# A change to a kernel

A Trainium2 kernel in raw Bass. Each change is traced through the code before it is run; then its result is given, and at the end why.

## The inputs

From the reference program:

~~~python
D_MODEL = 1024
BATCH = 1
SEQ = 256
DEPTH = 2
DEC_BATCH = 8
DEC_SEQ = 8
PAST_LEN = 2048
PAGE_SIZE = 128
ROPE_THETA = 500000.0
RMS_EPS = 1e-6
Q_BLOCK = 128
D_FF = 2816
H_A = 8
DH_A = 64
W_A = H_A * DH_A
LORA_W = 32
LORA_A = 32
LORA_G = 96
GN_EPS = 64e-5
A_COLS = 3 * W_A + LORA_W + LORA_A + LORA_G
H_B = 8
DH_B = 64
W_B = H_B * DH_B
DILATED_GROUPS = ((128, 1), (512, 4), (2048, 16))
N_GROUPS_B = len(DILATED_GROUPS)
WIN_MAX = max(w for w, _ in DILATED_GROUPS)
ROT_B = DH_B // 4
B_COLS = (N_GROUPS_B + 2) * W_B
H_C = 8
DNOPE = 64
DROPE = 32
DV = 64
Q_LORA = 384
KV_LORA = 256
W_C = H_C * DV
C_COLS = Q_LORA + KV_LORA + DROPE
N_BRANCH = 3
GATE_COLS = N_BRANCH * D_MODEL
IN_COLS = A_COLS + B_COLS + C_COLS + GATE_COLS
kernel_name = 'hybrid_rwkv7_dilated_mla_decode_step'
~~~

The reference program's inputs, by name, type and shape:

~~~text
x_prompt: float32 [1, 256, 1024]
x_sample: float32 [8, 8, 1024]
cache_mla_ckv: float32 [2, 160, 128, 256]
cache_mla_krope: float32 [2, 160, 128, 32]
cache_swa_k: float32 [2, 8, 2048, 8, 64]
cache_swa_v: float32 [2, 8, 2048, 8, 64]
state_rwkv_wkv: float32 [2, 8, 8, 64, 64]
state_rwkv_shift: float32 [2, 8, 1696]
page_table: int32 [8, 16]
w_in: float32 [2, 1024, 8000]
b_gate: float32 [2, 3072]
w_branch_a: float32 [2, 512, 1024]
w_branch_b: float32 [2, 512, 1024]
w_branch_c: float32 [2, 512, 1024]
w_out: float32 [2, 1024, 1024]
a_mu: float32 [2, 1696]
a_w0: float32 [2, 512]
a_w2: float32 [2, 32, 512]
a_a0: float32 [2, 512]
a_a2: float32 [2, 32, 512]
a_g2: float32 [2, 96, 512]
a_kk: float32 [2, 512]
a_ka: float32 [2, 512]
a_rk: float32 [2, 8, 64]
a_ln_w: float32 [2, 512]
a_ln_b: float32 [2, 512]
c_q_norm: float32 [2, 384]
c_q_up: float32 [2, 384, 768]
c_kv_norm: float32 [2, 256]
c_kv_up: float32 [2, 256, 1024]
f1_wg: float32 [2, 1024, 2816]
f1_wu: float32 [2, 1024, 2816]
f1_wd: float32 [2, 2816, 1024]
f2_wg: float32 [2, 1024, 2816]
f2_wu: float32 [2, 1024, 2816]
f2_wd: float32 [2, 2816, 1024]
n_f1_pre: float32 [2, 1024]
n_f1_post: float32 [2, 1024]
n_mix_pre: float32 [2, 1024]
n_mix_post: float32 [2, 1024]
n_f2_pre: float32 [2, 1024]
n_f2_post: float32 [2, 1024]
~~~

## The kernel

This version passes the check below. Parts that the changes do not touch are left out, as marked.

~~~python
from contextlib import ExitStack
import numpy as np
import concourse.bass as bass
from concourse import mybir
F32 = mybir.dt.float32
I32 = mybir.dt.int32
ALU = mybir.AluOpType
ACT = mybir.ActivationFunctionType
AX = mybir.AxisListType.X
P = 128
D_MODEL, DEPTH, D_FF = 1024, 2, 2816
SEQ, NB, TS, PAST, PAGE, N_POOL = 256, 8, 8, 2048, 128, 160
NS = NB * TS
T = SEQ + NS
KD, KF = D_MODEL // P, D_FF // P
H, DH = 8, 64
W_A = H * DH
A_COLS, B_COLS, C_COLS = 3 * W_A + 160, 5 * W_A, 672
Q_LORA, KV_LORA, DROPE, DNOPE = 384, 256, 32, 64
# ... lines 20 to 28 left out
SW_PARTS = (4, 4, 2)
# ... lines 30 to 49 left out
def constants():
    c = np.zeros((P, NCONST), np.float32)
    def put(name, a):
        at, w = CONST[name]
# ... lines 54 to 71 left out
    both = lambda a: np.concatenate([a, a]) * 1.0
# ... lines 73 to 106 left out
    for g, (w, d) in enumerate(GROUPS_B):
        ok = (jq >= n) & ((jq - n) % d == 0)
        m[:, SW_OWN + g * TS:SW_OWN + (g + 1) * TS] = np.where(ok, 0.0, NEG)
# ... lines 110 to 128 left out
    for i in range(40):
        depth = KD if i // 8 % 2 == 0 else 4
        if step < depth:
            return i, step, depth
        step -= depth
    return 40, 0, KD
# ... lines 135 to 140 stand in the diff
DEAL_AT["heads"] = DEAL_AT["units"] + 6 * DEAL_UNIT + DEAL_ROPE
DEAL_AT["ml"] = DEAL_AT["heads"] + 8 * DEAL_HEAD + 2
def complete(steps, kind):
    return sum(tile_of(i)[0] == kind for i in range(dealt(min(steps, N_DEAL))[0]))
SWK, SWV = SW_TILES * W_A, SW_TILES * W_A
def weight_units(io):
# ... lines 147 to 160 left out
    for n, br in enumerate("abc"):
        for u in (2 * n, 2 * n + 1):
            out.append((("pg", u), [cols(io["w_in"], KD, CG + 512 * u, CG + 512 * u + 512)]))
        out.append((("br", br), [cols(io["w_branch_" + br], 4, 0, D_MODEL)]))
# ... lines 165 to 169 left out
    slot, last, before, turn = [], {}, [], 0
# ... lines 171 to 177 left out
        elif name[0] in ("br", "wo"):
# ... lines 179 to 197 left out
def build(nc, io):
    SCB, SCC = DH ** -0.5, (DNOPE + DROPE) ** -0.5
    with ExitStack() as ctx:
# ... lines 201 to 213 left out
        gc = cut_(ys, 0, KD, T)
        ya, yb, yc = [v.rearrange("p (k t) -> p k t", k=4) for v in (ya, yb, yc_flat)]
        lora = sb("lora", 2 * W_A)
        sml = sb("sml", 16)
# ... lines 218 to 223 left out
        ps = ctx.enter_context(nc.psum_tensor("ps", [P, 8, 512], F32))
# ... lines 225 to 229 left out
        def cut(buf, at, a, b, rows=P):
# ... lines 231 to 258 left out
        PBc = cut(reg, 0, 3, C_COLS)
# ... lines 260 to 279 left out
        kvup = [reg[:, 6624:6624 + 1024], lora[:, :]]
# ... lines 281 to 284 left out
        ckvT = cut(reg, 16448, 3, T)
        rt2 = big[:, 2560:2560 + 512]
        olT = reg[:, 7648:7648 + 1024].rearrange("p (c h t) -> p c h t", c=2, h=H)
        QRz = reg[:, 2016:2016 + 2048].rearrange("p (i b n) -> p i b n", i=4, b=NB)
        PnL = ring[0:NS, 11928:11928 + NS]
        PTl = ring[0:NS, 11992:11992 + NS]
        Pown = ring[0:NS, 12056:12056 + TS]
        kr_at = [(big, 3072, big, 5120, big, 7168), (ring, 0, ring, 2048, ring, 4096), (reg, 8672, reg, 10720, reg, 12768), (reg, 13280, ring, 9088, ring, 11136)]
        KRc = [[cut(b0, at0, 8, KV_LORA), cut(b1, at1, 8, KV_LORA)] for b0, at0, b1, at1, _, _ in kr_at]
        KRr = [buf[:, at:at + 512] for _, _, _, _, buf, at in kr_at]
        QL = reg[:, 15328:15328 + 1024].rearrange("p (c b n) -> p c b n", c=2, b=NB)
        KTl = [buf[:, at:at + 2048].rearrange("p (s c k) -> p s c k", s=2, c=2) for buf, at in ((big, 0), (ring, 4608))]
        KRT = [ring[:, 6656 + 512 * i:7168 + 512 * i] for i in range(2)]
        Pl = big[:, 2048:2048 + 1024]
# ... lines 299 to 306 left out
        s_kr = [sem(f"pages_in_{i}") for i in range(4)]
# ... lines 308 to 310 left out
        S = {n: sem(n) for n in STEPS}
        per_layer = [s_dve, s_par, s_sml, s_out, s_state, s_wkv, s_shin, s_shout] + s_vw + s_kw + s_slot + list(S.values())
        units = weight_units(io)
        slot_of, before = weight_slots(units)
        uidx = {name: i for i, (name, _) in enumerate(units)}
        def landed(name):
            i = uidx[name]
            return s_slot[slot_of[i]], 16 * sum(len(units[j][1]) for j in range(i + 1) if slot_of[j] == slot_of[i])
# ... lines 319 to 325 left out
        def wslot(name, k, n, at=0):
            o = slot_of[uidx[name]] * SLOT + at
            return ring[:, o:o + k * n].rearrange("p (k n) -> p k n", k=k)
        def latent_out(e):
            return (S["lt_dve"], e // 2 + 1) if e % 2 else (S["lt_act"], e // 2 + 1)
        def evicted(n, e):
            b, a = n // 2, n % 2
            i = e - 9 * b - 4 * a - 1
            return KRT[b % 2] if i < 0 else KTl[n % 2][:, i % 2, i // 2, :]
# ... lines 335 to 348 left out
        def window(cache, l, b, part):
            src = lay(cache, l)[:, b].rearrange("a (p r) n -> p (a r) n", r=16)
# ... lines 351 to 361 left out
        def values(sp, l, b):
            if b >= 2:
                sp.wait_ge(S["sw_pv"], b - 1)
            for i, n in enumerate(SW_PARTS):
                dst = Vw[b % 2][:, 4 * i:4 * i + n, :]
                if i == 2:
                    dst = ring[:, 5120 * (b % 2) + 4096:5120 * (b % 2) + 5120]
                sp.dma_start(dst, window(io["cache_swa_v"], l, b, i)).then_inc(s_vw[b % 2], 16)
# ... lines 370 to 383 left out
        def attention_rest(sp, l):
# ... lines 385 to 388 left out
            def query_up(i):
                src = lay(io["c_q_up"], l)[:, i // 2 * P:i // 2 * P + P, i % 2 * 384:i % 2 * 384 + 384]
# ... lines 391 to 459 left out
        def _(pool):
            with pool.Fori(0, DEPTH) as l:
# ... lines 462 to 464 left out
                for b in range(NB):
                    for n in ("k", "v"):
# ... lines 467 to 470 left out
                        src = lay(io["cache_swa_" + n], l)[:, b, TS:PAST].rearrange("a r n -> (a r n)")
# ... lines 472 to 475 left out
                for b in range(NB):
# ... lines 477 to 485 left out
                    src = io["cache_mla_krope"].rearrange("l n (s r) c -> (l n s) (r c)", s=8)
                    pool.indirect_dma_start(out=KRr[b % 4], out_offset=None, in_=src, in_offset=rows_of(0)).then_inc(s_kr[b % 4], 16)
                    src = io["cache_mla_ckv"].rearrange("l n (s r) c -> (l n s) (r c)", s=16)
# ... lines 489 to 493 left out
        def _(pe):
            pe.wait_ge(s_once, ONCE)
            def mm(out, lhsT, rhs, first=True, last=True):
                return pe.matmul(out, lhsT, rhs, start=first, stop=last, skip_group_check=True)
            def tr(out, in_, rows=P):
                return pe.transpose(out, in_, ident[0:rows, 0:rows])
# ... lines 500 to 565 left out
                        u = ("br", "ab"[tile // 8])
# ... lines 567 to 727 left out
            def outputs(g):
                t, bank, i = chunk(g), 5 if g == 4 else 4, g % 2
# ... lines 730 to 774 left out
            def prompt(base, scores, rows, count, cap):
                def values(n):
                    hd, r0 = n % H, 64 * (n % 2)
                    pe.wait_ge(S["prompt_pt"], base + n + 1)
                    if n >= 2:
                        pe.wait_ge(S["prompt_y"], base + n - 1)
                    for i in range(n // H + 1):
                        q = mm(ps[r0:r0 + 64, 5, P * (n % 2):P * (n % 2) + P], rows[:, i, hd * 64:hd * 64 + 64], PTp[n % 2][:, i, :], i == 0, i == n // H)
                    q.then_inc(S["prompt_o"], 1)
# ... lines 784 to 797 left out
            def sw_prompt():
                pe.wait_ge(S["qk_ev"], 16)
                pe.wait_ge(S["roots"], ROOTS["y"])
                def scores(n):
                    t, hd = n // H, n % H
                    r0 = 64 * (hd % 2)
                    if n >= 2:
                        pe.wait_ge(S["prompt_s"], n - 1)
                    for g in range(3):
                        col = (n % 2) * 1024 + g * 256
                        o = ps[:, col // 512, col % 512:col % 512 + (t + 1) * P]
                        q = mm(o, qT[r0:r0 + 64, 4 * g + hd // 2, t * P:t * P + P], kT[r0:r0 + 64, hd // 2, 0:(t + 1) * P])
                    q.then_inc(S["prompt_mm"], 1)
                prompt(0, scores, PBv, DEAL_SW, DEAL_AT["lat"])
            def sw_sample():
# ... lines 813 to 818 left out
                q.then_inc(S["ckvT"], 1)
                def transposes(n):
                    b, part = n // 3, n % 3
                    pe.wait_ge(s_kw[part], 16 * (b + 1))
                    for c in range(4):
                        if c >= 2:
                            pe.wait_ge(S["kt_act"], 3 * n + c - 1)
                        elif n:
                            pe.wait_ge(S["kt_act" if c == 0 else "kt_dve"], 3 * n if c == 0 else n)
                        for t in range(SW_PARTS[part]):
                            q = tr(ps[:, 4 + c % 2, t * P:t * P + P], Kw[:, 4 * part + t, c * P:c * P + P])
                        q.then_inc(S["kt_T"], 1)
                def scores(n):
                    b, part = n // 3, n % 3
                    if n == 0:
                        pe.wait_ge(S["ckvT_ev"], 1)
                    if part == 0 and b:
                        pe.wait_ge(S["sw_masked"], b)
                    pe.wait_ge(S["kt_act"], 3 * n + 3)
                    pe.wait_ge(S["kt_dve"], n + 1)
                    kt, nt = KTw[n % 2], SW_PARTS[part]
                    tail = lambda c, a: kt[:, c, 0:nt * P].rearrange("p (t k) -> p t k", t=nt)[:, :, a:P]
                    o = lambda c, bank, at, w: ps[32 * c:32 * c + 2 * TS, bank, at:at + w]
                    if part < 2:
                        for c in range(4):
                            mm(o(c, part, 0, 512), Qbd[:, b, 2, c, :], kt[:, c, :])
                        for c in range(4):
                            mm(o(c, 2, P * part, P), Qbd[:, b, 1, c, :], tail(c, 96))
                        for c in range(4):
                            q = mm(o(c, 3, 32 * part, 32), Qbd[:, b, 0, c, :], tail(c, 120))
                    else:
                        for c in range(4):
                            mm(o(c, 2, 2 * P, 2 * P), Qbd[:, b, 1, c, :], kt[:, c, 0:2 * P])
                        for c in range(4):
                            mm(o(c, 3, 64, 64), Qbd[:, b, 0, c, :], tail(c, 96))
                        for g in range(3):
                            for c in range(4):
                                q = mm(o(c, 3, P + g * TS, TS), Qbd[:, b, g, c, :], kT[:, c, SEQ + TS * b:SEQ + TS * b + TS])
                    q.then_inc(S["sw_mm"], 1)
                def shares(b, r):
                    if r == 0:
                        pe.wait_ge(S["sw_p"], b + 1)
                        if b:
                            pe.wait_ge(S["sw_pt"], 3 * b)
                    elif r == 1:
                        if b:
                            pe.wait_ge(S["sws_done"], b)
                    else:
                        pe.wait_ge(S["sw_pt"], 3 * b + 1)
                    for t in range(4 * r, min(4 * r + 4, SW_TILES)):
                        at = t * P if t < 8 else SW_G1 + 2 * P + (t - 8) * P
                        q = tr(ps[:, 6 + r % 2, (t % 4) * P:(t % 4) * P + P], Sw[b % 2][:, at:at + P])
                    if r == 2:
                        q = tr(ps[0:NS, 6, 2 * P:3 * P], PnF)
                    q.then_inc(S["sw_PT"], 1)
                def values(b):
                    pe.wait_ge(S["sw_pt"], 3 * b + 3)
                    pe.wait_ge(s_vw[b % 2], 48 * (b // 2 + 1))
                    o = lambda c: ps[32 * c:32 * c + 2 * TS, 7, 0:P]
                    for t in range(SW_TILES):
                        for c in range(4):
                            mm(o(c), PTw[:, t, 32 * c:32 * c + 2 * TS], Vw[b % 2][:, t, c * P:c * P + P], t == 0, False)
                    for c in range(4):
                        q = mm(o(c), PTn[:, 32 * c:32 * c + 2 * TS], PBv[0:NS, 2, c * P:c * P + P], False, True)
                    q.then_inc(S["sw_pv"], 1)
                def by_channel(b):
                    pe.wait_ge(S["sw_own"], b + 1)
                    tr(ps[:, 7, P:2 * P], Ow).then_inc(S["sw_y"], 1)
                transposes(0)
                for n in range(3 * NB + 6):
                    b, part = n // 3, n % 3
# ... lines 890 to 902 left out
            def latent_prep():
# ... lines 904 to 937 left out
                for hd in range(H):
                    for c in range(2):
                        q = tr(ps[:, 1 + hd // 2, (hd % 2) * 256 + c * P:(hd % 2) * 256 + c * P + P], kvup[c][:, hd * P:hd * P + P])
# ... lines 941 to 943 left out
                for hd in range(H):
                    if hd >= 2:
                        pe.wait_ge(S["qcT_ev"], hd - 1)
                    for i, t0, rows in TOK_TILES:
                        q = tr(ps[0:96, (5, 0)[hd % 2], t0:t0 + rows], qrow[0:rows, i, hd * 96:hd * 96 + 96], rows)
# ... lines 949 to 952 left out
                for hd in range(H):
                    for c in range(2):
                        q = mm(ps[:, 1 + c, NS * hd:NS * hd + NS], kvT[:, hd, c * P:c * P + P], qcT[0:64, hd, SEQ:T])
                q.then_inc(S["ql"], 1)
                deal(2)
            def ml_prompt():
                pe.wait_ge(S["kv_ev"], 3)
                pe.wait_ge(S["prep_ev"], 2)
                pe.wait_ge(S["ql_ev"], 1)
                def scores(n):
                    t, hd = n // H, n % H
                    if n >= 2:
                        pe.wait_ge(S["prompt_s"], 2 * H + n - 1)
# ... lines 966 to 971 stand in the diff
                pe.wait_ge(S["gate"], 24)
                pe.wait_ge(S["br_ev"], 2 * KD)
# ... lines 974 to 1020 stand in the diff
                        pe.wait_ge(S["ml_p"], b + 1)
                    if b or r:
                        pe.wait_ge(S["ml_pt"], 2 * b + r)
                    for u in range(4):
# ... lines 1025 to 1072 stand in the diff
                    u = ("wo", m // 4)
                    pe.wait_ge(*landed(u))
                    if m >= 4:
                        pe.wait_ge(S["down_y"], DOWN0["mix"] + m - 3)
                    w = wslot(u, KD, 512)
                    for k in range(KD):
# ... lines 1079 to 1099 left out
        def _(act):
            act.wait_ge(s_once, ONCE)
            def root(tag, v, src, eps=None):
                act.activation(v, src, ACT.Ln, **({} if eps is None else {"bias": C("eps")[:, eps:eps + 1]})).then_inc(S["logs"], 1)
                act.wait_ge(S["logs"], ROOTS[tag])
                act.activation(v, v, ACT.Exp, scale=-0.5).then_inc(S["roots"], 1)
# ... lines 1106 to 1110 left out
            def square_x(tag, f=None):
                if not f:
                    logs_table()
                for k in range(KD):
                    if f:
                        act.wait_ge(S["x_" + f], k + 1)
                    act.activation(sqb[:, k, :], x[:, k, :], ACT.Square, scale=D_MODEL ** -0.5).then_inc(S["squared"], 1)
                norm(tag)
            def down(f, half, twice=False):
                logs_table()
                for m in range(KD):
                    act.wait_ge(S["down_d"], DOWN0[f] + m + 1)
                    act.activation(yt[:, m, :], ps[:, m % 4, 0:T], ACT.Copy, scale=pp(f + "_post", m))
                    act.activation(h[:, m, :], ps[:, m % 4, 0:T], ACT.Square, scale=D_MODEL ** -0.5 / half).then_inc(S["down_y"], 1)
# ... lines 1125 to 1132 left out
            def rwkv():
# ... lines 1134 to 1145 left out
                for m in range(4):
                    act.wait_ge(S["lora_wa"], m + 1)
                    act.activation(S_[0][:, m, :], ps[:, 2 * m % 6, 0:T], ACT.Sigmoid, bias=pp("a_w0", m))
                    act.activation(S_[1][:, m, :], ps[:, (2 * m + 1) % 6, 0:T], ACT.Sigmoid, bias=pp("a_a0", m)).then_inc(S["a_ready"], 1)
# ... lines 1150 to 1157 left out
                act.activation(S_[7], S_[3], ACT.Exp, scale=-1.0).then_inc(S["exps"], 1)
# ... lines 1159 to 1203 left out
            def latent_roots():
                act.wait_ge(S["latent_ms"], 6)
                act.activation(sml[:, 8:14], sml[:, 8:14], ACT.Ln).then_inc(S["latent_root"], 1)
                act.wait_ge(S["latent_root"], 1)
                act.activation(sml[:, 8:14], sml[:, 8:14], ACT.Exp, scale=-0.5).then_inc(S["latent_root"], 1)
            def bc_proj():
                rows_out(21)
                for c in range(16):
                    if c == 8:
                        act.wait_ge(S["y_centred"], 1)
                        act.activation(y_sq, S_[8], ACT.Square, scale=DH ** -0.5).then_inc(S["y_sq"], 1)
# ... lines 1215 to 1220 left out
            def gates_out(upto):
                for n in range(gates_done[0], upto):
                    gates_done[0] = n + 1
                    bank = 6 + (n % 8 + 16 * (n // 8)) % 2
                    dst = (mt, gb, gc)[n // 8][:, n % 8, :]
                    act.wait_ge(S["pgm"], n + 1)
                    act.activation(dst, ps[:, bank, 0:T], ACT.Tanh, scale=0.5, bias=pp("b_gate", n)).then_inc(S["gate"], 1)
            def sw_prompt():
                for n in range(16):
                    act.wait_ge(S["prompt_nm"], n + 1)
                    scores = Sp[n % 2][:, :, 0:(n // H + 1) * P]
                    act.activation(scores, scores, ACT.Exp, scale=SCB, bias=sml[:, 2 + n % 2:3 + n % 2], accum_out=sml[:, 4 + n % 2:5 + n % 2]).then_inc(S["prompt_e"], 1)
# ... lines 1233 to 1235 left out
            def sw_sample():
# ... lines 1237 to 1243 left out
                act.wait_ge(S["ckvT"], 1)
                act.activation(ckvT[:, 0:2, :], ps[:, 0:2, 0:T], ACT.Copy)
                act.activation(ckvT[0:96, 2, :], ps[0:96, 2, 0:T], ACT.Copy).then_inc(S["ckvT_ev"], 1)
                act.wait_ge(s_out, N_ROWS_OUT)
                keys_out(0)
                for n in range(3 * NB + 1):
                    if n + 1 < 3 * NB:
                        keys_out(n + 1)
                    if n % 3 == 0 and n:
                        b = n // 3 - 1
                        act.wait_ge(S["sw_nm"], b + 1)
                        act.activation(Sw[b % 2], Sw[b % 2], ACT.Exp, scale=SCB, bias=sml[:, 2:3], accum_out=sml[:, 4:5]).then_inc(S["sw_e"], 1)
            def latent_prep():
# ... lines 1257 to 1261 left out
                for i, bank in enumerate((5, 0)):
                    act.wait_ge(S["kv_mm"], i + 2)
                    act.activation(vrow[:, i, :], ps[:, bank, :], ACT.Copy).then_inc(S["kv_ev"], 1)
# ... lines 1265 to 1272 left out
                for hd in range(H):
                    act.wait_ge(S["qcT"], hd + 1)
                    act.activation(qcT[0:96, hd, :], ps[0:96, (5, 0)[hd % 2], 0:T], ACT.Copy).then_inc(S["qcT_ev"], 1)
                    gates_out(complete(DEAL_AT["heads"] + DEAL_HEAD * hd, "gate"))
                act.wait_ge(S["ql"], 1)
                for c in range(2):
                    q = act.activation(QL[:, c, :, :].rearrange("p b (h j) -> p h b j", h=H), ps[:, 1 + c, :].rearrange("p (h b j) -> p h b j", h=H, b=NB), ACT.Copy)
                q.then_inc(S["ql_ev"], 1)
            def ml_prompt():
                for n in range(16):
                    act.wait_ge(S["prompt_nm"], 2 * H + n + 1)
                    scores = Sp[n % 2][:, 0, 0:(n // H + 1) * P]
                    act.activation(scores, scores, ACT.Exp, scale=SCC, bias=sml[:, 2 + n % 2:3 + n % 2], accum_out=sml[:, 4 + n % 2:5 + n % 2]).then_inc(S["prompt_e"], 1)
# ... lines 1286 to 1292 stand in the diff
                        act.wait_ge(S["ml_mm"], n - 1)
# ... lines 1294 to 1314 stand in the diff
                square_x("f1_pre")
                ffn("f1")
                square_x("mix_pre", "f1")
                rwkv()
                bc_proj()
# ... lines 1320 to 1329 left out
        def _(dve):
# ... lines 1331 to 1349 left out
            def post(tag, f):
# ... lines 1351 to 1356 left out
                done = scaled(0)
                for j in range(KD // 2):
                    mine = done
                    if j + 1 < KD // 2:
                        done = scaled(j + 1)
# ... lines 1362 to 1463 left out
            pair = lambda bank: ps[:, bank, :].rearrange("p (m x c) -> p m x c", m=4, x=2)
            def masks(g):
                dve.wait_ge(S["xp"], g + 1)
                dve.tensor_tensor(XA[:, 0, :, 0], quarter(1, 256), mask("m8p", CHUNK, 4), ALU.mult)
                dve.tensor_tensor(XA[:, 0, :, 1], pair(2)[:, :, 0], mask("m8Tp", CHUNK, 4), ALU.mult).then_inc(S["masked"], 1)
# ... lines 1469 to 1558 left out
            def latent_squares(i):
# ... lines 1560 to 1563 left out
                for j, (c0, w) in enumerate(parts):
                    part, ms = PBc[0:rows, i, c0:c0 + w], sml[0:rows, 8 + 2 * i + j:9 + 2 * i + j]
# ... lines 1566 to 1592 left out
            def prompt_attention(tag, y, one_group):
                base = PROMPT0[tag]
                w = lambda n: (n // H + 1) * P
                src = lambda n: (ps[:, n % 2, 0:w(n)] if one_group else
                                 ps[:, 2 * (n % 2):2 * (n % 2) + 2, :].rearrange("p b k -> p (b k)")[:, 0:768].rearrange("p (g k) -> p g k", g=3)[:, :, 0:w(n)])
                def finish(n):
                    r0, m, t = 64 * (n % 2), (n % H) // 2, n // H
                    dve.wait_ge(S["prompt_o"], base + n + 1)
                    dve.tensor_copy(y[r0:r0 + 64, m, t * P:t * P + P], ps[r0:r0 + 64, 5, P * (n % 2):P * (n % 2) + P]).then_inc(S["prompt_y"], 1)
                    dve.wait_ge(S["prompt_y"], base + n + 1)
                for i in range(19):
                    if i < 16:
                        t = i // H
                        dve.wait_ge(S["prompt_mm"], base + i + 1)
                        scores = Sp[i % 2][:, 0, 0:w(i)] if one_group else Sp[i % 2][:, :, 0:w(i)]
# ... lines 1608 to 1637 left out
            def branch_out(n, gate, product):
                m = n % KD
                dve.wait_ge(S["brm"], n + 1)
                dve.wait_ge(S["gate"], n + 1)
                if n < KD:
                    dve.scalar_tensor_tensor(out=mt[:, m, :], in0=gate[:, m, :], scalar=1.0, in1=product, op0=ALU.add, op1=ALU.mult).then_inc(S["br_ev"], 1)
                else:
                    link(dve.scalar_tensor_tensor(out=gate[:, m, :], in0=gate[:, m, :], scalar=1.0, in1=product, op0=ALU.add, op1=ALU.mult))
                    dve.tensor_tensor(mt[:, m, :], gate[:, m, :], mt[:, m, :], ALU.add).then_inc(S["br_ev"], 1)
                dve.wait_ge(S["br_ev"], n + 1)
            def sw_sample():
# ... lines 1649 to 1663 left out
                def masked(b):
                    Sb = Sw[b % 2]
                    dve.wait_ge(S["sw_mm"], 3 * b + 3)
                    dve.tensor_tensor_reduce(Sb, ps[:, 0:4, :].rearrange("p b k -> p (b k)")[:, 0:SW_COLS], C("sws"), 1.0, NEG,
                                             ALU.add, ALU.max, sml[:, 0:1]).then_inc(S["sw_masked"], 1)
                    dve.wait_ge(S["sw_masked"], b + 1)
                    dve.tensor_scalar(sml[:, 2:3], sml[:, 0:1], -SCB, None, ALU.mult).then_inc(S["sw_nm"], 1)
                    dve.wait_ge(S["sw_nm"], b + 1)
                def groups(b):
                    Sb = Sw[b % 2]
                    part = lambda at, t, w: Sb[:, at:at + t * w].rearrange("p (t k) -> p t k", t=t)
# ... lines 1675 to 1686 left out
                def shares_out(b, r):
                    dve.wait_ge(S["sw_PT"], 3 * b + r + 1)
                    n = 4 if r < 2 else 2
                    if r == 2:
                        dve.tensor_copy(PTn, ps[0:NS, 6, 2 * P:3 * P])
                    dve.tensor_copy(PTw[:, 4 * r:4 * r + n, :], ps[:, 6 + r % 2, 0:n * P].rearrange("p (t n) -> p t n", t=n)).then_inc(S["sw_pt"], 1)
                    dve.wait_ge(S["sw_pt"], 3 * b + r + 1)
                def divided(b):
                    dve.wait_ge(S["sw_pv"], b + 1)
                    dve.tensor_scalar(Ow, ps[:, 7, 0:P], sml[:, 6 + b % 2:7 + b % 2], None, ALU.mult).then_inc(S["sw_own"], 1)
                    dve.wait_ge(S["sw_own"], b + 1)
                def result(b):
                    dve.wait_ge(S["sw_y"], b + 1)
                    for r in range(2):
                        src = ps[64 * r:64 * r + 64, 7, P:2 * P].rearrange("p (c x) -> p c x", c=4)[:, :, TS * r:TS * r + TS]
                        q = dve.tensor_copy(yb[64 * r:64 * r + 64, :, tokens(b)], src)
                    q.then_inc(S["sws_done"], 1)
                    dve.wait_ge(S["sws_done"], b + 1)
                dve.wait_ge(s_out, N_ROWS_OUT)
                keys_out(0)
                for n in range(3 * NB + 6):
                    b, part = n // 3, n % 3
# ... lines 1709 to 1720 left out
                    if part == 2 and 1 <= b <= NB:
                        shares_out(b - 1, 0)
                        shares_out(b - 1, 1)
            def latent_prep():
# ... lines 1725 to 1730 left out
                dve.tensor_copy(kfull[64:96, :, :], ckvT[64:96, 2, 0:SEQ].unsqueeze(1).to_broadcast([32, H, SEQ])).then_inc(S["prep_ev"], 1)
# ... lines 1732 to 1740 left out
                link(dve.memset(QRz, 0.0))
                for i in range(4):
                    q = dve.tensor_copy(QRz[32 * i:32 * i + 32, i].rearrange("p b (h j) -> p b h j", h=H),
                                        qcT[64:96, :, SEQ:T].rearrange("p h (b j) -> p b h j", b=NB))
                link(q)
# ... lines 1746 to 1759 stand in the diff
                    dve.wait_ge(S["ml_own"], b + 1)
                def maximum(b):
                    dve.wait_ge(S["ml_mm"], 2 * b + 2)
                    dve.tensor_reduce(sml[0:NS, 2:3], Pown, AX, ALU.max)
                    link(dve.tensor_reduce(sml[:, 0:1], ps[:, 2 * (b % 2):2 * (b % 2) + 2, :], mybir.AxisListType.XY, ALU.max))
                    link(dve.tensor_copy(sml[0:NS, 1:2], sml[NS:P, 0:1]))
                    link(dve.tensor_reduce(sml[0:NS, 3:4], sml[0:NS, 0:3], AX, ALU.max))
                    dve.tensor_scalar(sml[0:NS, 4:5], sml[0:NS, 3:4], -SCC, None, ALU.mult)
                    dve.tensor_scalar(sml[NS:P, 4:5], sml[0:NS, 3:4], -SCC, None, ALU.mult).then_inc(S["ml_nm"], 1)
                    dve.wait_ge(S["ml_nm"], b + 1)
                def own_share(b):
                    dve.wait_ge(S["ml_exp"], b + 1)
                    if b:
                        dve.memset(PnL[:, TS * (b - 1):TS * b], 0.0)
                    dve.tensor_copy(PnL[:, TS * b:TS * b + TS], Pown).then_inc(S["ml_p"], 1)
                    dve.wait_ge(S["ml_p"], b + 1)
                def divisor(b):
                    link(dve.tensor_copy(sml[0:NS, 9:10], sml[NS:P, 8:9]))
                    link(dve.tensor_reduce(sml[0:NS, 11:12], sml[0:NS, 8:11], AX, ALU.add))
                    link(dve.reciprocal(sml[0:NS, 12:13], sml[0:NS, 11:12]))
                    link(dve.tensor_copy(sml[NS:P, 12:13], sml[0:NS, 12:13]))
                    dve.tensor_scalar(Div[b % 2], C("ist"), sml[:, 12:13], None, ALU.mult).then_inc(S["ml_div"], 1)
                    dve.wait_ge(S["ml_div"], b + 1)
                def shares_out(b, r):
                    dve.wait_ge(S["ml_PT"], 2 * b + r + 1)
                    if r:
                        dve.tensor_copy(PTl, ps[0:NS, 7, 448:512])
                    dve.tensor_copy(PTL[:, 4 * r:4 * r + 4, :], ps[:, 6, :].rearrange("p (t n) -> p t n", t=4)).then_inc(S["ml_pt"], 1)
                    dve.wait_ge(S["ml_pt"], 2 * b + r + 1)
                def result(b):
# ... lines 1790 to 1817 stand in the diff
                dve.tensor_copy(pidx[:, :], pidf[:, :]).then_inc(S["pages_ready"], 1)
                dve.wait_ge(S["pages_ready"], 1)
                dve.tensor_scalar(pidf[:, 0:NB], pidf[:, 0:NB], float(8 * N_POOL), None, ALU.add)
                link(dve.tensor_scalar(pidf[:, NB:], pidf[:, NB:], float(16 * N_POOL), None, ALU.add))
                ffn("f1")
# ... lines 1823 to 1826 left out
                prompt_attention("mlp", yc, True)
# ... lines 1828 to 1834 left out
_OUT = {"yT": (P, KD, T), "o_ckv_p": (DEPTH, 1, SEQ, KV_LORA), "o_ckv_s": (DEPTH, NB, TS, KV_LORA),
        "o_krope_p": (DEPTH, 1, SEQ, DROPE), "o_krope_s": (DEPTH, NB, TS, DROPE),
# ... lines 1837 to 1839 left out
def kernel(**inputs):
# ... lines 1841 to 1843 left out
    def by_channel(v, tiles):
        out = np.zeros((v.shape[0], P, len(tiles)) + v.shape[2:], v.dtype)
        for m, (c0, rows) in enumerate(tiles):
            out[:, :rows, m] = v[:, c0:c0 + rows]
        return out
# ... lines 1849 to 1867 left out
    io = {n: nc.dram_tensor(f"in_{n}_dram", arrays[n].shape, mybir.dt.from_np(arrays[n].dtype), kind="ExternalInput").ap()
          for n in _IN}
    for n, shape in _OUT.items():
        io[n] = nc.dram_tensor(f"out_{n}_dram", shape, F32, kind="ExternalOutput").ap()
# ... lines 1872 to 1884 left out
~~~

## The check

Each version is built for the chip and then run in the instruction-level simulator with its race detector on. The run must end, and the outputs must be finite and agree with the reference within bounds. A version can fail by a data race, a semaphore race, a deadlock, NaN or inf, wrong values, a read of memory that it has not written, or a refusal by the build. The simulator fills memory that was never written with NaN and refuses most reads of bytes that still belong to an earlier tile.

## Change 1, to the kernel above

~~~diff
--- before.py
+++ after.py
@@ -135,6 +135,7 @@
 def tile_of(i):
     part = i // 8
     return ("gate" if part % 2 == 0 else "branch"), 8 * (part // 2) + i % 8
+TAIL_BANK = (4, 5, 0, 1, 2, 3, 7, 6)
 N_DEAL = 2 * (64 + 32) + 64
 DEAL_AT = {"sw": DEAL_QK, "lat": 96}
 DEAL_AT["units"] = DEAL_AT["lat"] + DEAL_LAT
@@ -966,6 +967,19 @@
                     w = (t + 1) * P
                     mm(ps[:, n % 2, 0:w], qcT[0:96, hd, t * P:t * P + P], kfull[0:96, hd, 0:w]).then_inc(S["prompt_mm"], 1)
                 prompt(2 * H, scores, vrow, DEAL_ML, N_DEAL)
+            def prompt_branch(m):
+                if m == 0:
+                    pe.wait_ge(*landed(("br", "c")))
+                if TAIL_BANK[m] == 4:
+                    pe.wait_ge(S["lt_act"], 9 * NB // 2)
+                    pe.wait_ge(S["lt_dve"], 9 * NB // 2)
+                if TAIL_BANK[m] == 7:
+                    pe.wait_ge(S["ml_olT"], NB)
+                if TAIL_BANK[m] < 4:
+                    pe.wait_ge(S["ml_exp"], NB)
+                w = wslot(("br", "c"), 4, D_MODEL)
+                for k in range(4):
+                    mm(ps[:, TAIL_BANK[m], 0:SEQ], w[:, k, m * P:m * P + P], yc[:, k, 0:SEQ], k == 0, k == 3)
             def ml_sample():
                 pe.wait_ge(S["prompt_y"], 2 * H + 16)
                 pe.wait_ge(S["ml_prep"], 1)
@@ -974,47 +988,49 @@
                 def emptied(e):
                     if e >= 0:
                         pe.wait_ge(*latent_out(e))
-                def transposes(n):
+                def transposed(n, g):
                     b, a = n // 2, n % 2
-                    pe.wait_ge(s_kr[b % 4], l * (48 * NB // 4) + 48 * (b // 4 + 1))
-                    e = 9 * b + 5 * a
-                    if a == 0:
-                        emptied(e - 2)
-                        for g in range(4):
-                            q = tr(ps[:, 4 + e % 2, g * P:g * P + P], KRr[b % 4][:, g * P:g * P + P])
-                        q.then_inc(S["lt_T"], 1)
-                        e += 1
-                    for c in range(2):
+                    if b >= NB or g >= 5 - a:
+                        return
+                    if g == 0:
+                        pe.wait_ge(s_kr[b % 4], l * (48 * NB // 4) + 48 * (b // 4 + 1))
+                    e = 9 * b + 5 * a + g
+                    emptied(e - 2)
+                    i = g - 1 + a
+                    for t in range(4):
+                        src = KRr[b % 4][:, t * P:t * P + P] if i < 0 else KRc[b % 4][i % 2][:, 4 * a + t, i // 2 * P:i // 2 * P + P]
+                        q = tr(ps[:, 4 + e % 2, t * P:t * P + P], src)
+                    q.then_inc(S["lt_T"], 1)
+                def scores(n, c):
+                    b, a = n // 2, n % 2
+                    if b >= NB:
+                        return
+                    if c == 0:
+                        if a == 0 and b >= 2:
+                            pe.wait_ge(S["ml_exp"], b - 1)
+                        done = 9 * b + 5 + 4 * a
+                        pe.wait_ge(S["lt_act"], (done + 1) // 2)
+                        pe.wait_ge(S["lt_dve"], done // 2)
+                    bank = 2 * (b % 2) + a
+                    o = lambda r, at, w: ps[64 * r:64 * r + NS, bank, at:at + w]
+                    if c < 2:
                         for r in range(2):
-                            emptied(e - 2)
-                            for t in range(4):
-                                q = tr(ps[:, 4 + e % 2, t * P:t * P + P], KRc[b % 4][r][:, 4 * a + t, c * P:c * P + P])
-                            q.then_inc(S["lt_T"], 1)
-                            e += 1
-                def scores(n):
-                    b, a = n // 2, n % 2
-                    if a == 0 and b >= 2:
-                        pe.wait_ge(S["ml_exp"], b - 1)
-                    done = 9 * b + 5 + 4 * a
-                    pe.wait_ge(S["lt_act"], (done + 1) // 2)
-                    pe.wait_ge(S["lt_dve"], done // 2)
-                    bank, kt = 2 * (b % 2) + a, KTl[n % 2]
-                    o = lambda r, at, w: ps[64 * r:64 * r + NS, bank, at:at + w]
-                    for c in range(2):
-                        for r in range(2):
-                            mm(o(r, 0, 512), QL[:, c, b, :], kt[:, r, c, :], c == 0, False)
+                            mm(o(r, 0, 512), QL[:, c, b, :], KTl[n % 2][:, r, c, :], c == 0, False)
+                        return
                     for i in range(4):
                         for r in range(2):
                             q = mm(o(r, i * P, P), QRz[:, i, b, :], KRT[b % 2][:, (2 * r + a) * P:(2 * r + a) * P + P], False, i == 3)
                     q.then_inc(S["ml_mm"], 1)
-                    if a == 1:
-                        if b >= 2:
-                            pe.wait_ge(S["ml_olT"], b - 1)
-                        o = ps[0:NS, 7, 256:256 + TS]
-                        tk = slice(SEQ + TS * b, SEQ + TS * b + TS)
-                        for c in range(2):
-                            mm(o, QL[:, c, b, :], ckvT[:, c, tk], c == 0, False)
-                        mm(o, QRz[64:96, 2, b, :], ckvT[64:96, 2, tk], False, True).then_inc(S["ml_s"], 1)
+                def own_tokens(b):
+                    if b >= NB:
+                        return
+                    if b >= 2:
+                        pe.wait_ge(S["ml_osb"], b - 1)
+                    o = ps[0:NS, 7, 256:256 + TS]
+                    tk = slice(SEQ + TS * b, SEQ + TS * b + TS)
+                    for c in range(2):
+                        mm(o, QL[:, c, b, :], ckvT[:, c, tk], c == 0, False)
+                    mm(o, QRz[64:96, 2, b, :], ckvT[64:96, 2, tk], False, True).then_inc(S["ml_s"], 1)
                 def shares(b, r):
                     if r == 0:
                         pe.wait_ge(S["ml_exp"], b + 1)
@@ -1025,48 +1041,86 @@
                         q = tr(ps[:, 6, u * P:u * P + P], Pl[:, (4 * r + u) * P:(4 * r + u) * P + P])
                     if r:
                         pe.wait_ge(S["ml_own"], min(b + 2, NB))
+                        if b:
+                            pe.wait_ge(S["ml_osb"], b)
                         q = tr(ps[0:NS, 7, 448:512], PnL, NS)
                     q.then_inc(S["ml_PT"], 1)
-                def values(b):
-                    pe.wait_ge(S["ml_pt"], 2 * b + 2)
+                def values(b, part):
+                    if not 0 <= b < NB:
+                        return
+                    if part == 0:
+                        pe.wait_ge(S["ml_pt"], 2 * b + 2)
+                        pe.wait_ge(S["ml_own"], min(b + 2, NB))
+                        if b:
+                            pe.wait_ge(S["ml_olT"], b)
                     o = lambda r: ps[64 * r:64 * r + NS, 7, 0:KV_LORA]
-                    for u in range(8):
+                    for u in range(4 * part, 4 * part + 4):
                         for r in range(2):
                             mm(o(r), PTL[:, u, 64 * r:64 * r + NS], KRc[b % 4][r][:, u, :], u == 0, r == 1 and u == 7)
-                    mm(o(0), PTl, PBc[0:NS, 2, Q_LORA:Q_LORA + KV_LORA], False, True).then_inc(S["ml_pv"], 1)
+                    if part:
+                        mm(o(0), PTl, PBc[0:NS, 2, Q_LORA:Q_LORA + KV_LORA], False, True).then_inc(S["ml_pv"], 1)
                 def by_channel(b):
+                    if not 0 <= b < NB:
+                        return
                     pe.wait_ge(S["ml_osb"], b + 1)
                     pe.wait_ge(S["ml_div"], b + 1)
+                    pe.wait_ge(S["ml_pt"], min(2 * b + 4, 2 * NB))
                     for c in range(2):
                         q = mm(ps[:, 7, 320 + c * NS:320 + c * NS + NS], Osb[:, c * P:c * P + P], Div[b % 2])
                     q.then_inc(S["ml_oT"], 1)
-                transposes(0)
-                for n in range(2 * NB + 3):
-                    b, a = n // 2, n % 2
-                    if n + 1 < 2 * NB:
-                        transposes(n + 1)
-                    if a == 0 and b >= 2:
-                        by_channel(b - 2)
-                    if n < 2 * NB:
-                        scores(n)
-                    if 1 <= b <= NB:
-                        shares(b - 1, a)
-                        if a:
-                            values(b - 1)
+                for g in range(5):
+                    transposed(0, g)
+                for b in range(NB + 1):
+                    n = 2 * b
+                    transposed(n + 1, 0)
+                    scores(n, 0)
+                    transposed(n + 1, 1)
+                    scores(n, 1)
+                    transposed(n + 1, 2)
+                    scores(n, 2)
+                    values(b - 2, 0)
+                    transposed(n + 1, 3)
+                    values(b - 2, 1)
+                    if b == NB:
+                        prompt_branch(0)
+                    n = 2 * b + 1
+                    transposed(n + 1, 0)
+                    own_tokens(b)
+                    scores(n, 0)
+                    transposed(n + 1, 1)
+                    scores(n, 1)
+                    transposed(n + 1, 2)
+                    if b:
+                        shares(b - 1, 0)
+                    if b == NB:
+                        prompt_branch(1)
+                    transposed(n + 1, 3)
+                    scores(n, 2)
+                    if b:
+                        shares(b - 1, 1)
+                    transposed(n + 1, 4)
+                    by_channel(b - 2)
+                prompt_branch(2)
+                values(NB - 1, 0)
+                values(NB - 1, 1)
+                prompt_branch(3)
+                by_channel(NB - 1)
+                prompt_branch(4)
                 pe.wait_ge(S["ml_olT"], NB)
                 for hd in range(H):
                     r0 = 64 * (hd % 2)
                     for c in range(2):
-                        q = mm(ps[r0:r0 + 64, 0, (hd // 2) * NS:(hd // 2) * NS + NS], kvup[c][:, hd * P + 64:hd * P + P], olT[:, c, hd, :], c == 0, c == 1)
+                        q = mm(ps[r0:r0 + 64, 6, (hd // 2) * NS:(hd // 2) * NS + NS], kvup[c][:, hd * P + 64:hd * P + P], olT[:, c, hd, :], c == 0, c == 1)
                 q.then_inc(S["ml_yc"], 1)
+                prompt_branch(5)
+                prompt_branch(6)
             def mix():
                 pe.wait_ge(S["ml_done"], 1)
-                u = ("br", "c")
-                pe.wait_ge(*landed(u))
-                w = wslot(u, 4, D_MODEL)
+                prompt_branch(7)
+                w = wslot(("br", "c"), 4, D_MODEL)
                 for m in range(KD):
                     for k in range(4):
-                        q = mm(ps[:, m, 0:T], w[:, k, m * P:m * P + P], yc[:, k, :], k == 0, k == 3)
+                        q = mm(ps[:, TAIL_BANK[m], SEQ:T], w[:, k, m * P:m * P + P], yc[:, k, SEQ:T], k == 0, k == 3)
                     q.then_inc(S["brm"], 1)
                 pe.wait_ge(S["br_ev"], 24)
                 for m in range(KD):
@@ -1286,7 +1340,7 @@
                     gates_out(complete(DEAL_AT["ml"] + DEAL_ML * n, "gate"))
                 gates_out(24)
             def ml_sample():
-                def pages_out(n):
+                def pages_out(n, between=None):
                     b, a = n // 2, n % 2
                     first = 9 * b + 5 * a
                     if n >= 2:
@@ -1294,21 +1348,29 @@
                     for e in range(first + first % 2, first + 5 - a, 2):
                         act.wait_ge(S["lt_T"], e + 1)
                         act.activation(evicted(n, e), ps[:, 4, :], ACT.Copy).then_inc(S["lt_act"], 1)
+                        if between:
+                            between()
+                            between = None
+                    if between:
+                        between()
+                def exponentials(b):
+                    act.wait_ge(S["ml_nm"], b + 1)
+                    if b:
+                        act.wait_ge(S["ml_PT"], 2 * b)
+                    pair = ps[:, 2 * (b % 2):2 * (b % 2) + 2, :]
+                    act.activation(Pl.rearrange("p (a k) -> p a k", a=2), pair, ACT.Exp, scale=SCC, bias=sml[:, 4:5], accum_out=sml[:, 8:9])
+                    act.activation(Pown, Pown, ACT.Exp, scale=SCC, bias=sml[0:NS, 4:5], accum_out=sml[0:NS, 10:11]).then_inc(S["ml_exp"], 1)
                 pages_out(0)
-                for n in range(2 * NB + 3):
-                    b, a = n // 2, n % 2
-                    if a == 0 and b >= 2:
+                for b in range(NB + 2):
+                    if b < NB:
+                        pages_out(2 * b + 1, (lambda: exponentials(b - 1)) if b else None)
+                    elif b == NB:
+                        exponentials(NB - 1)
+                    if b >= 2:
                         act.wait_ge(S["ml_pv"], b - 1)
                         act.activation(Osb, ps[:, 7, 0:KV_LORA], ACT.Copy).then_inc(S["ml_osb"], 1)
-                    if n + 1 < 2 * NB:
-                        pages_out(n + 1)
-                    if a == 0 and 1 <= b <= NB:
-                        act.wait_ge(S["ml_nm"], b)
-                        if b >= 2:
-                            act.wait_ge(S["ml_PT"], 2 * b - 2)
-                        pair = ps[:, 2 * ((b - 1) % 2):2 * ((b - 1) % 2) + 2, :]
-                        act.activation(Pl.rearrange("p (a k) -> p a k", a=2), pair, ACT.Exp, scale=SCC, bias=sml[:, 4:5], accum_out=sml[:, 8:9])
-                        act.activation(Pown, Pown, ACT.Exp, scale=SCC, bias=sml[0:NS, 4:5], accum_out=sml[0:NS, 10:11]).then_inc(S["ml_exp"], 1)
+                    if b + 1 < NB:
+                        pages_out(2 * b + 2)
             def mix():
                 down("mix", 1.0, True)
             with act.Fori(0, DEPTH) as l:
@@ -1746,14 +1808,15 @@
                 dve.memset(PnL, 0.0).then_inc(S["ml_prep"], 1)
                 dve.wait_ge(S["ml_prep"], 1)
             def ml_sample():
-                def pages_out(n):
+                def page_out(n, g):
                     b, a = n // 2, n % 2
-                    first = 9 * b + 5 * a
+                    e = 9 * b + 5 * a + g
+                    if b >= NB or g >= 5 - a or e % 2 == 0:
+                        return
                     if n >= 2:
                         dve.wait_ge(S["ml_mm"], n - 1)
-                    for e in range(first + 1 - first % 2, first + 5 - a, 2):
-                        dve.wait_ge(S["lt_T"], e + 1)
-                        dve.tensor_copy(evicted(n, e), ps[:, 5, :]).then_inc(S["lt_dve"], 1)
+                    dve.wait_ge(S["lt_T"], e + 1)
+                    dve.tensor_copy(evicted(n, e), ps[:, 5, :]).then_inc(S["lt_dve"], 1)
                 def own_scores(b):
                     dve.wait_ge(S["ml_s"], b + 1)
                     dve.tensor_tensor(Pown, ps[0:NS, 7, 256:256 + TS], C("mls", NS), ALU.add).then_inc(S["ml_own"], 1)
@@ -1790,28 +1853,38 @@
                     dve.wait_ge(S["ml_oT"], b + 1)
                     dve.tensor_copy(olT[:, :, :, TS * b:TS * b + TS], ps[:, 7, 320:320 + 2 * NS].rearrange("p (c h j) -> p c h j", c=2, h=H)).then_inc(S["ml_olT"], 1)
                     dve.wait_ge(S["ml_olT"], b + 1)
-                pages_out(0)
-                for n in range(2 * NB + 3):
-                    b, a = n // 2, n % 2
-                    if a == 0 and 1 <= b <= NB:
+                for g in range(5):
+                    page_out(0, g)
+                for b in range(NB + 1):
+                    if b:
                         maximum(b - 1)
-                    if n + 1 < 2 * NB:
-                        pages_out(n + 1)
-                    if a == 0 and b >= 2:
-                        result(b - 2)
-                    if a == 0 and 1 <= b <= NB:
+                    if b >= 3:
+                        result(b - 3)
+                    for g in range(4):
+                        page_out(2 * b + 1, g)
+                    if b:
                         own_share(b - 1)
+                    if b < NB:
+                        own_scores(b)
+                    page_out(2 * b + 2, 0)
+                    if b:
                         divisor(b - 1)
-                    if a == 1 and b < NB:
-                        own_scores(b)
-                    if 1 <= b <= NB:
-                        shares_out(b - 1, a)
+                    for g in range(1, 3):
+                        page_out(2 * b + 2, g)
+                    if b:
+                        shares_out(b - 1, 0)
+                    page_out(2 * b + 2, 3)
+                    if b:
+                        shares_out(b - 1, 1)
+                    page_out(2 * b + 2, 4)
+                for b in (NB - 2, NB - 1):
+                    result(b)
                 dve.wait_ge(S["ml_yc"], 1)
-                dve.tensor_copy(yc[:, :, SEQ:T], ps[:, 0, 0:4 * NS].rearrange("p (m t) -> p m t", m=4)).then_inc(S["ml_done"], 1)
+                dve.tensor_copy(yc[:, :, SEQ:T], ps[:, 6, 0:4 * NS].rearrange("p (m t) -> p m t", m=4)).then_inc(S["ml_done"], 1)
                 dve.wait_ge(S["ml_done"], 1)
             def mix():
                 for n in range(2 * KD, 3 * KD):
-                    branch_out(n, gc, ps[:, n % KD, 0:T])
+                    branch_out(n, gc, ps[:, TAIL_BANK[n % KD], 0:T])
                 post("mix_post", "mix")
             with dve.Fori(0, DEPTH) as l:
                 dve.wait_ge(s_par, 16 * 5)
~~~

### Trace

1. Hunks in order.
 - `TAIL_BANK = (4,5,0,1,2,3,7,6)` is new.
 - PE gains `prompt_branch(m)`, which writes `ps[:, TAIL_BANK[m], 0:SEQ]` and reads the `("br","c")` slot and `yc[..., 0:SEQ]`.
 - PE `transposes` becomes `transposed(n,g)` (banks 4/5), and `scores` splits into c=0,1,2 (banks 0-3). `own_tokens` is separated (bank 7, 256:264), and `shares` gains an `ml_osb` wait.
 - PE `values` splits in two (bank 7, 0:256), `by_channel` gains an `ml_pt` wait, and a new loop interleaves these pieces. `ml_yc` moves from bank 0 to bank 6, and `mix` writes only `SEQ:T`.
 - ACT `pages_out` takes `between`, and `exponentials` runs inside it.
 - DVE has `page_out(n,g)`, a new loop order, `result` one iteration later, `yc` read from bank 6, and `branch_out` reading `TAIL_BANK`.

2. Are the pieces of `transposed` the same as before? For a=0, g=0..4 gives i=-1..3; for a=1, g=0..3 gives i=0..3. `evicted` computes `e - 9*b - 4*a - 1`, which is g-1 for a=0 and 5+g-5=g for a=1. The source uses r=i%2 and c=i//2, and the destination uses `[:, i % 2, i // 2, :]`. They agree.

3. Eviction counts. e runs 0..71, so each of `lt_act` and `lt_dve` reaches 36, which is `9 * NB // 2`. For n=2 (b=1, a=0), done=14 asks 7 of each: odd e are 1,3,5,7,9,11,13, seven in all. `page_out(n)` waits `ml_mm >= n-1`, so `scores(n-2,2)` has finished before KTl[n%2] is overwritten. KRT[b%2] is rewritten at n=2b, after `scores(2b-2)` and so after b-2's reads. Closed.

4. Deadlock, middle trip b=3. PE: `transposed(7,0)` has e=32 and needs e=30, evicted for n=6 in trip 2. `scores(6,0)` needs all of n=6; DVE's `page_out(6,4)` is last in trip 2 and ACT's `pages_out(6)` ends ACT's trip 2. `transposed(7,2)` (e=34) needs e=32, ACT's first eviction of n=7 or DVE's by parity; 32 is even, so ACT evicts it before `exponentials(2)`. That eviction waits for nothing later in PE.
 `values(1,0)` needs `ml_pt >= 4` (trip 2's `shares_out(1,1)`), `ml_own >= 3` and `ml_olT >= 1`. The last is `result(0)`, which DVE runs in trip 3 after `maximum(2)`; its `by_channel(0)` ended PE's trip 2. It closes.

5. Second half of trip 3. `transposed(8,0)` (e=36) needs e=34, ACT's second eviction, after `exponentials(2)`. That waits `ml_nm >= 3` and `ml_PT >= 4`, both met by trip 2's shares and DVE's first call. `own_tokens(3)` waits `ml_osb >= 2`, i.e. Osb(1), which needs `ml_pv >= 2` from `values(1,1)` earlier. `shares(2,0)` needs `ml_exp`/`ml_p >= 3`; DVE's `own_share(2)` follows `page_out(7,3)`, whose transpose PE has issued. `shares(2,1)` needs `shares_out(2,0)`, behind `page_out(8,2)`, and PE issued `transposed(8,2)` before. `by_channel(1)` waits `ml_pt >= 6`, `shares_out(2,1)`, behind `page_out(8,3)`, issued before `shares(2,1)`. No cycle.

6. Bank 7 collisions: the Trainium skill's PSUM page says any two engines on one bank and quadrant collide. The accesses, in PE order within trip b:
 - `values(b-2)` waits for `shares_out(b-2,1)`, `own_scores(b-1)` and `result(b-3)`.
 - `own_tokens(b)` waits `ml_osb >= b-1`.
 - `shares(b-1,1)` waits `ml_own >= min(b+1,8)` and `ml_osb >= b-1`.
 - `by_channel(b-2)` waits `ml_pt >= 2b`, and the next `values(b-1)` waits `ml_olT >= b-1`.
 Each reader is released before the next writer. ACT's Osb read also meets no DVE read: the three DVE reads are already finished, and `own_scores(b)` needs `own_tokens(b)`.

7. Does `own_tokens(1)`, which has no wait, collide with `own_scores(0)`? PE's `scores(2,0)` waits `lt_dve >= 7`, whose seventh is e=13, `page_out(2,4)`. DVE issues it after `own_scores(0)` and its `dve.wait_ge(S["ml_own"], b + 1)`. Ordered.

8. Accumulation groups left open. Between `values(b,0)` and `values(b,1)` PE touches only banks 4/5. Between `scores(n,0)` and `scores(n,2)` it uses 4/5, 6 and 7, and the score bank only in `scores(n,1)` itself. The two r halves start on different quadrants. No group loses its bits. In `mix`, `start` on `SEQ:T` clears bits of the bank, but the PSUM page says data stay, and columns 0:SEQ are complete. `brm` follows both parts.

9. Single SBUF buffers. PTL/PTl: `shares_out(b-1,0)` waits for a `ml_PT` that PE issues after `values(b-2,1)`. Pl: `exponentials(b-1)` waits `ml_PT >= 2(b-1)`. Osb: rewriting follows `ml_pv`, which comes after the earlier `by_channel`. Div[(b-1)%2]: `result(b-3)` precedes `divisor(b-1)`. Pown: `own_scores(b)` comes after `own_share(b-1)`, which waited `ml_exp`. sml 8:11: `exponentials(b-1)` waits `ml_nm >= b`, behind `divisor(b-2)`. All ordered.

10. Tail, b=8. PE: `values(6)`, `prompt_branch(0)` on bank 4 after 36/36, `shares(7,0)`, `prompt_branch(1)` on bank 5 under the same waits, `shares(7,1)`, `by_channel(6)`. `prompt_branch(2)` on bank 0 waits `ml_exp >= 8`, behind every score read. `values(7)` needs `ml_olT >= 7`: `result(5)` is in DVE's trip 8 and `result(6)` after its loop. `by_channel(7)` needs `ml_osb >= 8`; ACT's `range(NB + 2)` reaches b=9 for Osb(7). `ml_yc` on bank 6 is past `ml_pt >= 16`. Bank 7 for m=6 follows `ml_olT >= 8`, and bank 6 for m=7 follows `ml_done`. Closed.

11. Is prompt `yc` written before `prompt_branch`? `pe.wait_ge(S["prompt_y"], 2 * H + 16)` covers all of it. `ml_done` later writes only `SEQ:T`, and `mix` reads those after it.

12. Pages. Page p reuses page p-4's buffers; `values(p-4)` is now in PE's trip p-2, while `transposed(2p,0)` is in trip p-1. A gate on `ml_pv >= p-3` would be reachable. The gpsimd gate lines are left out.

13. Can `pe.wait_ge(*landed(("br", "c")))` hang? It now precedes `shares(7,0)` and `values(7)`. KRc[3][1] is at ring 9088..11136 and PnL/PTl are near 12000, still in use then, while KTl/KRT at ring 4608..7680 are free after `ml_mm` 16, and KRc[1] at 0..4096 after `values(5)`. If the slot's load waited for `ml_pv` 8 or `ml_done`, PE would hang. The slot table and its `before` gates are left out, so this stays open and nothing printed makes the failure follow.

14. Weighing. Values, counts, bank hand-offs and cyclic waits all close on printed lines. The riskiest new access is bank 7, shared by five writers and readers, closed by `ml_osb`, `ml_olT`, `ml_own` and `ml_pt` waits. The remaining doubt is a hang at the earlier `landed` wait. The forecast is a pass.

Verdict before the run: it passes the check (chance of passing: 77 in 100).

### Result

The version passed the check.

## Why change 1 passed

A near version failed with a data race:

~~~text
PsumBankConflict: PSUM bank conflict (core 0): PE WRITE(ps) and the earlier Activation READ(ps) both use PSUM bank 7, partitions 0-31, and nothing orders them: the earlier instruction is Activation instruction #401 and engine PE is only synchronized with Activation instructions through #400.
Prior Instruction I-8228 : ACT Activation wait:S[ml_pv]>=7 out=[dt.float32@ring_set+8704:[[12288, 128], [1, 256]]] in=[dt.float32@ps_set+3584:[[4096, 128], [1, 256]], 0, 1, 0] func=ActivationFunctionType.Copy  update:S[ml_osb]++1
[cut]
~~~

From that version to this one:

~~~diff
--- before.py
+++ after.py
@@ -1042,4 +1042,6 @@
                     if r:
                         pe.wait_ge(S["ml_own"], min(b + 2, NB))
+                        if b:
+                            pe.wait_ge(S["ml_osb"], b)
                         q = tr(ps[0:NS, 7, 448:512], PnL, NS)
                     q.then_inc(S["ml_PT"], 1)
~~~

The easiest place to break is bank 7 in the drain trip, b = `NB` = 8. There `values(6, 1)` raises `ml_pv` to 7, and Activation copies `ps[:, 7, 0:KV_LORA]` into `Osb`. PE then runs `shares(7, 1)`, whose `tr(ps[0:NS, 7, 448:512], PnL, NS)` writes the same bank, at other columns. In trips 2 to 7 `own_tokens(b)` has already waited `ml_osb >= b - 1`. In trip 8 it returns at `if b >= NB`, so only the new `pe.wait_ge(S["ml_osb"], b)` with b = 7 orders the two.

The near version lacks that wait. Its message names the Activation read with `wait:S[ml_pv]>=7` and an update of `ml_osb`, against a PE write on bank 7, partitions 0-31. The PE instruction is cut from the message. It is likely this transpose: it is the first bank 7 write after `values(6, 1)`, since `prompt_branch(0)` and `prompt_branch(1)` use banks 4 and 5, and `by_channel(6)` waits `ml_osb >= 7`.

The deciding rule is in the message and in the Trainium skill's PSUM page: two engines may not use one bank and quadrant at once, even at disjoint columns.

On a chip. No chip run of this version is shown, and a pass in the simulator leaves that open.

The trace in hindsight. The forecast was right. Step 6 decided it: it lists `ml_osb >= b-1` on `shares(b-1,1)`, which at b = 8 is the needed 7. Neither it nor step 10 says that `own_tokens(8)` returns, so that this wait stands alone in that trip. Step 14 is false in "shared by five writers and readers": `ml_sample` alone has five PE writers (`own_tokens`, `shares`, `values`, `by_channel`, `prompt_branch(6)`) and four readers (`own_scores`, the `PTl` copy, the `Osb` copy, `result`), nine in all; `mix` then adds its own write, and `branch_out` its read. Step 8 is false in listing bank 7 between `scores(n, 0)` and `scores(n, 2)`: `own_tokens(b)` comes before `scores(n, 0)`, and apart from the score bank in `scores(n, 1)` itself only banks 4, 5 and 6 are written in between. Step 1 is inexact in that `mix` writes only `SEQ:T`: it also calls `prompt_branch(7)`, which writes `0:SEQ` of bank 6. Neither slip changes the outcome. Steps 12 and 13 rested on left-out lines, the page gates and the slot table with its gates; the pass settles both for the simulator.

To carry over. When a software-pipelined loop is re-ordered, walk the drain trip separately: where a stage returns early, its semaphore waits vanish too, so check that a wait covering the other engine's read still stands ahead of each later write to the same PSUM bank and quadrant.
